# A change to a kernel

A Trainium2 kernel in Tile. Each change is traced through the code before it is run; then its result is given, and at the end why.

## The inputs

From the reference program:

~~~python
D_MODEL = 1024
BATCH = 1
SEQ = 1024
DEPTH = 1
CHUNK = 64
Q_BLOCK = 128
SB_HEADS = 8
SB_HEAD_DIM = 64
SB_WIDTH = SB_HEADS * SB_HEAD_DIM
DA_HEADS = 4
DA_HEAD_DIM = 64
DA_V_DIM = 2 * DA_HEAD_DIM
DA_QK_WIDTH = DA_HEADS * 2 * DA_HEAD_DIM
DA_V_WIDTH = DA_HEADS * DA_V_DIM
D_FF = 2816
N_SUB = 3
EPS = 1e-6
NEG = -1e30
IN_SIZES = (SB_WIDTH, SB_WIDTH, SB_WIDTH, DA_QK_WIDTH, DA_QK_WIDTH, DA_V_WIDTH, D_MODEL, D_MODEL)
IN_WIDTH = sum(IN_SIZES)
IN_SPLITS = tuple(int(v) for v in np.cumsum(IN_SIZES)[:-1])
kernel_name = "hybrid_stickbreak_diffattn_macaron_block"
_drawn_inputs = setup_inputs
def setup_inputs(seed: int = 0) -> dict:
    key = jax.random.key(seed)
    ks = jax.random.split(key, 24)
    f32 = jnp.float32
    def dense(k, shape, fan_in):
        return jax.random.normal(k, shape, f32) * fan_in ** -0.5
    L, D, F = DEPTH, D_MODEL, D_FF
    return {
        "x": jax.random.normal(ks[0], (BATCH, SEQ, D), f32),
        "c": jax.random.normal(ks[1], (BATCH, D), f32),
        "w_ada": dense(ks[2], (L, D, N_SUB * 3 * D), D),
        "b_ada": 0.01 * jax.random.normal(ks[3], (L, N_SUB * 3 * D), f32),
        "norm_pre": 1.0 + 0.05 * jax.random.normal(ks[4], (L, N_SUB, D), f32),
        "norm_post": 1.0 + 0.05 * jax.random.normal(ks[5], (L, N_SUB, D), f32),
        "ffn1_w_gate": dense(ks[6], (L, D, F), D),
        "ffn1_w_up": dense(ks[7], (L, D, F), D),
        "ffn1_w_down": dense(ks[8], (L, F, D), F),
        "w_in": dense(ks[9], (L, D, IN_WIDTH), D),
        "da_lambda_q1": 0.1 * jax.random.normal(ks[10], (L, DA_HEAD_DIM), f32),
        "da_lambda_k1": 0.1 * jax.random.normal(ks[11], (L, DA_HEAD_DIM), f32),
        "da_lambda_q2": 0.1 * jax.random.normal(ks[12], (L, DA_HEAD_DIM), f32),
        "da_lambda_k2": 0.1 * jax.random.normal(ks[13], (L, DA_HEAD_DIM), f32),
        "da_subln": 1.0 + 0.05 * jax.random.normal(ks[14], (L, DA_V_DIM), f32),
        "w_branch_sb": dense(ks[15], (L, SB_WIDTH, D), SB_WIDTH),
        "w_branch_da": dense(ks[16], (L, DA_V_WIDTH, D), DA_V_WIDTH),
        "w_out": dense(ks[17], (L, D, D), D),
        "ffn2_w_gate": dense(ks[18], (L, D, F), D),
        "ffn2_w_up": dense(ks[19], (L, D, F), D),
        "ffn2_w_down": dense(ks[20], (L, F, D), F),
    }
def setup_inputs(seed=0):
    import zlib
    import numpy as np
    out = dict(_drawn_inputs(seed))
    spreads = {}
    factors = {'b_ada': 3.752,
     'da_lambda_q1': 198.08,
     'da_subln': 3.326,
     'da_lambda_q2': 40.2,
     'da_lambda_k2': 8.0}
    for name, (base, spread) in spreads.items():
        noise = np.random.default_rng([zlib.crc32(name.encode()), seed]).standard_normal(out[name].shape)
        drawn = base * np.exp(spread * noise) if base else spread * noise
        out[name] = __import__('jax').numpy.asarray(drawn.astype(out[name].dtype))
    for name, factor in factors.items():
        out[name] = (out[name] * factor).astype(out[name].dtype)
    return out
~~~

## The kernel

This version passes the check below. Parts that the changes do not touch are left out, as marked.

~~~python
import math
from contextlib import ExitStack
import numpy as np
import concourse.bacc as bacc
import concourse.bass as bass
import concourse.tile as tile
from concourse import mybir
from concourse.bass_utils import run_bass_kernel_spmd
from concourse.masks import make_identity
F32 = mybir.dt.float32
F32R = mybir.dt.float32r
BF16 = mybir.dt.bfloat16
AF = mybir.ActivationFunctionType
ALU = mybir.AluOpType
PSUM = bass.MemoryType.PSUM
DRAM = bass.MemoryType.DRAM
P = 128
D = 1024
S = 1024
NK = D // P
NT = S // P
HALF = 512
DFF = 2816
NFF = DFF // P
EPS = 1e-6
NEG = -1e30
DA_HEADS = 4
HD = 64
LAMBDA_INIT = 0.8 - 0.6 * math.exp(-0.3 * 0)
NPAIR = NFF // 2
ROWS = 4
QT = 13
NFIRST = 3
STEPS = ((6, 8, 10), (0, 3, 6, 9), (1, 3, 5, 7), (2, 6, 9), (2, 5, 8), (4, 6, 8))
STG = 6
SB = 6
WIDE = 4
EXP_LN_TABLE = 6
SCALE = 1.0 / math.sqrt(HD)
def build(ctx, tc, A, out):
    nc = tc.nc
    V, ACT, PE, POOL, SP = nc.vector, nc.scalar, nc.tensor, nc.gpsimd, nc.sync
    const = ctx.enter_context(tc.tile_pool(name="const", bufs=1))
    dram = ctx.enter_context(tc.tile_pool(name="dram", bufs=1, space=DRAM))
    upool = ctx.enter_context(tc.tile_pool(name="upool", bufs=1))
    wpool = ctx.enter_context(tc.tile_pool(name="wpool", bufs=1))
    extra = {}
    mpool = ctx.enter_context(tc.tile_pool(name="mpool", bufs=1))
    ident = const.tile([P, P], F32, name="ident")
    make_identity(nc, ident)
    ones = const.tile([P, P], F32, name="ones")
    V.memset(ones, 1.0)
    colsT = const.tile([P, 128], F32, name="colsT")
    badaT, npreT, npostT = colsT[:, :72], colsT[:, 72:96], colsT[:, 96:120]
    few = const.tile([P, 24], F32, name="few")
    eps, lnb, warm = (few[:, n:n + 1] for n in range(3))
    V.memset(eps, EPS)
    V.memset(lnb, -32.0 * math.log(2.0))
    const.tile([P, 24], F32, name="spare")
    h_dram = [dram.tile([NT, P, D], F32, name=f"h_dram{i}") for i in range(2)]
    def bank_bufs(tag):
        return {"bufs": 6} if tag == "pa" else {}
    c_dram = dram.tile([1, D], F32, name="c_dram")
    def mod_sum(w, c, col, add, scale=1.0):
        return V.tensor_tensor_reduce(out=w, in0=w, in1=c, scale=scale, scalar=add, op0=ALU.mult, op1=ALU.add, accum_out=col)
    def mod_col(mp, j, c, add, scale=None, t=None):
        if t is None:
            t = const.tile([P, NK], F32, name=f"modcol{j}")
        for k in range(NK):
            w = mp.tile([P, D], F32, name="wada", tag="row", bufs=ROWS - 1)
            SP.dma_start(w, A["wada"][j * NK + k])
            mod_sum(w, c, t[:, k:k + 1], add[:, k:k + 1], 1.0 if scale is None else scale[:, k:k + 1])
            yield
        return t
    def pre_cols(i):
        return badaT[:, (3 * i + 1) * NK:(3 * i + 2) * NK], npreT[:, i * NK:(i + 1) * NK]
    def post_cols(i):
        return badaT[:, (3 * i + 2) * NK:(3 * i + 3) * NK], npostT[:, i * NK:(i + 1) * NK]
    def prepare_pre(i):
        add, scale = pre_cols(i)
        return V.scalar_tensor_tensor(add, add, 1.0, scale, ALU.add, ALU.mult)
    def prepare_cols():
        for i in range(3):
            if i > 0:
                prepare_pre(i)
            add, scale = post_cols(i)
            V.tensor_scalar_mul(scale, scale, 1.0 if i == 1 else 0.5)
            V.tensor_mul(add, add, scale)
    def silu_c(mp):
        c = mp.tile([P, D], F32, name="csil", tag="csil")
        SP.dma_start(c, c_dram.broadcast_to([P, D]))
        return c
    def mods(mp, i, c):
        b = yield from mod_col(mp, 3 * i, c, badaT[:, 3 * i * NK:(3 * i + 1) * NK])
        a = yield from mod_col(mp, 3 * i + 1, c, *pre_cols(i))
        ab[i] = a, b
    def mod_gate(mp, i, c):
        wide = mp.tile([P, 32], F32, name=f"gcol{i}", tag="gcol", bufs=1)
        V.memset(wide, 0.0)
        yield from mod_col(mp, 3 * i + 2, c, *post_cols(i), t=wide[:, :NK])
        turned = mp.tile([P, 32], F32, name=f"grow{i}", tag="growT", bufs=1)
        V.transpose(turned, wide)
        row = dram.tile([1, D], F32, name=f"g_dram{i}")
        for b in range(4):
            SP.dma_start(row.rearrange("o (k b c) -> b (o k) c", b=4, c=32)[b], turned[32 * b:32 * b + NK])
        gates[i] = row.broadcast_to([P, D])
    ab, gates = {}, {}
    after = []
    started = []
    made = []
    def split(src, pool=None, tag="ws", bufs=4, eng=V):
        raw = wpool.tile([P, D], F32, name="raw", tag="raw", bufs=2)
        SP.dma_start(raw, src)
        h = (pool or wpool).tile([P, D], F32R, name="wsH", tag=tag + "H", bufs=bufs)
        l = (pool or wpool).tile([P, D], F32R, name="wsL", tag=tag + "L", bufs=bufs)
        made[:] = ACT.copy(h, raw).ins, eng.tensor_sub(l, raw, h.bitcast(F32)).ins
        return h, l
    def rstd_of(src, parts=1):
        junk = mpool.tile([P, D + 64], BF16, name="junk", tag="junk", bufs=1)
        ss = mpool.tile([P, 2], F32, name="ss", tag="ss", bufs=4)
# ... lines 121 to 125 left out
        sq = mpool.tile([P, 1], F32, name="sq", tag="sq", bufs=4)
        ACT.activation(sq, ss[:, 0:1], AF.Sqrt, bias=eps)
        r = mpool.tile([P, 1], F32, name="rs", tag="rs", bufs=4)
        V.reciprocal(r, sq)
        return r
    def u_tile(c, k, half):
        pool = upool if half == 0 else extra["u1"]
        return pool.tile([P, HALF], F32R, name=f"u{c}{k}_{half}", tag=f"u{c}{k}_{half}")
    U, kept = {}, {}
    def pre_norm(src, eng=V):
        r = rstd_of(src)
        if eng is ACT:
            ACT.mul(src, src, r)
        else:
            eng.tensor_scalar_mul(src, src, r)
    def modulate(mp, ps, k, half, ab, mtag="u32", bufs=3, eng=V):
        a, b = ab
        u32 = mp.tile([P, HALF], F32, name="u32", tag=mtag, bufs=bufs)
        ACT.activation(u32, ps, AF.Identity, bias=b[:, k:k + 1], scale=a[:, k:k + 1])
        H, L = u_tile("H", k, half), u_tile("L", k, half)
        V.tensor_copy(H, u32)
        eng.tensor_sub(L, u32, H.bitcast(F32))
        U[k, half] = (H, L)
    def transposed(psum, hn, k, half, tag):
        ps = psum.tile([P, HALF], F32, name="tps", tag=tag, **bank_bufs(tag))
        for q in range(4):
            PE.transpose(ps[:, q * P:(q + 1) * P], hn[4 * half + q][:, k * P:(k + 1) * P], ident)
        return ps
    def transpose_half(mp, psum, hn, half, ab, ks=range(NK), tag="gu", **kw):
        for k in ks:
            modulate(mp, transposed(psum, hn, k, half, tag), k, half, ab, **kw)
            yield
    def mm3(ps, pairs):
        n = len(pairs)
        for i, ((aH, aL), (bH, bL)) in enumerate(pairs):
            PE.matmul(ps, aH, bH, start=i == 0, stop=False)
            PE.matmul(ps, aH, bL, start=False, stop=False)
            PE.matmul(ps, aL, bH, start=False, stop=i == n - 1)
    def wproj(ps, w, half):
        H, L = w
        mm3(ps, [((H[:, k * P:(k + 1) * P], L[:, k * P:(k + 1) * P]), U[k, half]) for k in range(NK)])
    def rstds(pool, srcs):
        n = len(srcs)
        ss = pool.tile([P, 4], F32, name="ss4", tag="ss4", bufs=2)
        for j, src in enumerate(srcs):
            junk = mpool.tile([P, D + 64], BF16, name="junk", tag="junk", bufs=1)
            ACT.activation(junk[:, :D], src, AF.Square, scale=1.0 / 32.0, accum_out=ss[:, j:j + 1])
            yield
        sq = pool.tile([P, 4], F32, name="sq4", tag="sq4", bufs=2)
        ACT.activation(sq[:, :n], ss[:, :n], AF.Sqrt, bias=eps)
        r = pool.tile([P, 4], F32, name="rs4", tag="rs4", bufs=2)
        V.reciprocal(r[:, :n], sq[:, :n])
        return r
    def post_norm_tile(y, g, res, dst, parts=1, tail=False):
        r = rstd_of(y, parts)
        cuts = [slice(0, HALF), slice(HALF, D)] if tail else [slice(0, D)]
        for c in cuts:
            V.scalar_tensor_tensor(y[:, c], y[:, c], r, g[:, c], ALU.mult, ALU.mult)
        for c in cuts:
            V.tensor_add(y[:, c], y[:, c], res[:, c])
            SP.dma_start(dst[:, c], y[:, c])
    def halves(pool, src, tag, bufs, w=HALF, eng=V):
        h = pool.tile([P, w], F32R, name=tag + "H", tag=tag + "H", bufs=bufs)
        l = pool.tile([P, w], F32R, name=tag + "L", tag=tag + "L", bufs=bufs)
        n = src.shape[1]
        h, l = h[:, :n], l[:, :n]
        ACT.copy(h, src)
        eng.tensor_sub(l, src, h.bitcast(F32))
        return h, l
    def take_first(hn, q):
        return V.tensor_sub(hn[q][:, :HALF], hn[4 + q][:, :HALF], hn[q][:, :HALF])
    def half1_blocks(pools, fp, psum, hn, abi, tag, taken=None):
        a, b = abi
        def operands(pool, names):
            for n in names:
                TB[n] = [[pool.tile([P, HALF], F32R, name=f"{n}{hl}", tag=f"{n}{hl}", bufs=4) for _ in range(4)] for hl in "HL"]
        operands(pools[0], ("T2", "B22", "T1"))
        if taken is not hn:
            for q in range(4):
                take_first(hn, q)
        def tile(n):
            return fp.tile([P, HALF], F32, name=n, tag="q", bufs=QT)
        def put(n, j, t):
            h, l = TB[n]
            h, l = h[j], l[j]
            ACT.copy(h, t)
            V.tensor_sub(l, t, h.bitcast(F32))
        def block(n, k, half, scale, bias, tag):
            t = tile(n)
            ACT.activation(t, transposed(psum, hn, k, half, tag), AF.Identity, bias=bias, scale=scale)
            return t
        b22, t2, early = [], [], set()
        for j in range(4):
            t1 = block("t1", j, 0, a[:, j:j + 1], 0.0, "pa")
            b22.append(block("b22", j + 4, 1, a[:, j + 4:j + 5], b[:, j + 4:j + 5], tag))
            t2.append(tile("t2"))
            V.tensor_sub(t2[j], b22[j], t1)
            put("T2", j, t2[j])
            put("T1", j, t1)
            if j in kept:
                V.tensor_sub(t2[j], kept.pop(j), t2[j])
                early.add(j)
            yield
        yield
        operands(pools[1], ("T3", "T4"))
        for j in range(4):
            put("B22", j, b22[j])
        for j in range(4):
            if j not in early:
                H21, L21 = (t.bitcast(F32) for t in U[j + 4, 0])
                V.tensor_sub(t2[j], H21, t2[j])
                V.tensor_add(t2[j], t2[j], L21)
            put("T4", j, t2[j])
        yield
        for j in range(4):
            t3 = block("t3", j, 1, a[:, j:j + 1], b[:, j:j + 1], tag)
            V.tensor_sub(t3, b22[j], t3)
            put("T3", j, t3)
        yield
    TB = {}
    def first_half(n, j):
        return U[j, 0] if n == "B11" else U[j + 4, 0]
    def product(ps, w, bs, first, blocks=range(4)):
        H, L = w
        for k in blocks:
            ks = slice(k * P, (k + 1) * P)
            bH, bL = bs(k)
            PE.matmul(ps, H[:, ks], bH, start=first and k == 0, stop=False, skip_group_check=not first)
            PE.matmul(ps, H[:, ks], bL, start=False, stop=False, skip_group_check=not first)
            PE.matmul(ps, L[:, ks], bH, start=False, stop=k == 3, skip_group_check=not first)
    class Matrix:
        def __init__(self, fp, psum, src, gate):
            self.fp, self.psum, self.src, self.gate = fp, psum, src, gate
            self.c, self.w, self.parts = {}, None, None
        def load(self, raw=None, **kw):
            wH, wL = self.raw_halves(self.src[:, 0:2], raw, **kw)
            self.w = {"A11": (wH[:, :HALF], wL[:, :HALF]), "A12": (wH[:, HALF:], wL[:, HALF:])}
        def raw_halves(self, src, raw, **kw):
            if raw is None:
                raw = wpool.tile([P, 2, HALF], F32, name="raw", tag="raw", bufs=2)
                SP.dma_start(raw, src)
            self.r1 = raw
            return halves(wpool, raw.rearrange("p a b -> p (a b)"), "ws", 4, D, **kw)
        def sums(self, late, again, tag="s"):
            r1 = self.r1
            if again:
                pool, t = (wpool, "raw") if tag == "s" else (late, "r0")
                r1 = pool.tile([P, 2, HALF], F32, name="raw", tag=t, bufs=2)
                SP.dma_start(r1, self.src[:, 0:2])
            r2 = self.r2 = self.fp.tile([P, 2, HALF], F32, name="raw2", tag="raw2", bufs=2)
            SP.dma_start(r2, self.src[:, 2:4])
            s21 = late.tile([P, 2, HALF], F32, name="s21", tag=tag, bufs=4)
            self.s34 = s34 = late.tile([P, 2, HALF], F32, name="s34", tag=tag, bufs=4)
            V.tensor_add(s21[:, 1], r2[:, 0], r2[:, 1])
            V.tensor_sub(s21[:, 0], s21[:, 1], r1[:, 0])
            H = wpool.tile([P, D], F32R, name="wsH", tag="wsH", bufs=4)
            L = wpool.tile([P, D], F32R, name="wsL", tag="wsL", bufs=4)
# ... lines 283 to 291 left out
        def sums34(self):
            H, L = halves(wpool, self.s34.rearrange("p a b -> p (a b)"), "ws", 4, D)
            self.w["S3"], self.w["S4"] = (H[:, :HALF], L[:, :HALF]), (H[:, HALF:], L[:, HALF:])
        def last(self):
            self.w["A22"] = halves(wpool, self.r2[:, 1], "ws", 4, D)
        def q(self):
            return self.fp.tile([P, HALF], F32, name="q", tag="q", bufs=QT)
        def out(self, n, src):
            if self.gate is None:
                t = src if n != "C21" else self.q()
                ACT.activation(t, src, AF.Silu)
            else:
                t = self.gate.c[n]
                self.product = V.tensor_mul(t, src, t)
            self.c[n] = t
        def start_parts(self):
            self.bank = self.psum.tile([P, HALF], F32, name="bank", tag="pa", bufs=6)
            for k in range(4):
                product(self.bank, self.w["A11"], lambda k: first_half("B11", k), True, (k,))
                if k == 3 and not self.held:
                    self.copy11()
                yield
            tag, bufs = self.second
            b = self.psum.tile([P, HALF], F32, name="bank2", tag=tag, bufs=bufs)
            for k in range(4):
                product(b, self.w["A12"], lambda k: first_half("B21", k), True, (k,))
                if k < 3:
                    yield
            if self.c11 is None:
                self.copy11()
            V.tensor_add(self.c11, b, self.c11)
            self.out("C11", self.c11)
        def copy11(self):
            self.c11 = self.q()
            return ACT.copy(self.c11, self.bank)
        second, held, c11 = ("pb", 1), False, None
        def part(self, n=1):
            if self.parts is None:
                if self.w is None:
                    self.load()
                self.parts = self.start_parts()
            for _ in range(n):
                next(self.parts, None)
        def start(self):
            self.part(8)
        def p6(self):
            product(self.bank, self.w["S2"], block_of("T2"), False)
            self.c12 = self.q()
            ACT.copy(self.c12, self.bank)
        def p5(self):
            self.b = self.psum.tile([P, HALF], F32, name="bank2", tag="pb", bufs=1)
            product(self.b, self.w["S1"], block_of("T1"), True)
            self.c22 = self.q()
            self.copied = ACT.copy(self.c22, self.b)
        def p7(self):
            product(self.bank, self.w["S3"], block_of("T3"), False)
            self.added = V.tensor_add(self.c22, self.bank, self.c22)
            self.out("C22", self.c22)
        def p3(self):
            product(self.b, self.w["S4"], block_of("B22"), False)
            V.tensor_add(self.c12, self.b, self.c12)
            self.out("C12", self.c12)
        def p4(self):
            product(self.bank, self.w["A22"], block_of("T4"), False)
            self.out("C21", self.bank)
    def block_of(n):
        H, L = TB[n]
        return lambda k: (H[k], L[k])
    def rest(late, m, between=None):
        m.sums(late, False)
        m.sums34()
        m.last()
        if between is not None:
            between()
        m.p6()
        m.p5()
        m.p7()
        m.p3()
        m.p4()
# ... lines 371 to 399 left out
    def hidden(late, c, hs, hd):
        a11, a12, a21, a22 = hs["C11"], hs["C21"], hs["C12"], hs["C22"]
        s21 = late.tile([P, 2, HALF], F32, name="s21", tag="s", bufs=4)
        s34 = late.tile([P, 2, HALF], F32, name="s34", tag="s", bufs=4)
# ... lines 404 to 407 left out
        for n, t in (("A11", a11), ("A12", a12), ("A22", a22)):
            hd[n, c] = dram.tile([P, HALF], F32, name=f"hd_{n}_{c}_{len(hd)}")
# ... lines 410 to 412 left out
    def store_queue(c):
        return POOL if c == NPAIR - 1 else SP
    def both(hd, n0, n1, c, t):
        d = dram.tile([P, 2, HALF], F32, name=f"d_{n0}_{c}")
        hd[n0, c], hd[n1, c] = d[:, 0], d[:, 1]
        store_queue(c).dma_start(d, t)
    def down_sums(fp, late, src, c, hd):
        r1 = wpool.tile([P, 2, HALF], F32, name="raw", tag="raw", bufs=2)
        SP.dma_start(r1, src[:, 0:2])
        r2 = fp.tile([P, 2, HALF], F32, name="raw2", tag="raw2", bufs=2)
        SP.dma_start(r2, src[:, 2:4])
        t21 = late.tile([P, 2, HALF], F32, name="t21", tag="s", bufs=4)
        t34 = late.tile([P, 2, HALF], F32, name="t34", tag="s", bufs=4)
# ... lines 426 to 429 left out
        both(hd, "T2", "T1", c, t21)
        both(hd, "T3", "T4", c, t34)
    def ffn(wg, wu, wd, start, pending, steps_fn, per_pair, steps2_fn, i, res_src, dst):
        hd = {}
        with tc.tile_pool(name="ffa", bufs=1, side="left", reuse_waits="tile") as fp, \
                tc.tile_pool(name="ffa_ps", bufs=1, space=PSUM, reuse_waits="tile") as psum:
            mats = {}
            def pair(c):
                g = Matrix(fp, psum, A[wg][c], None)
                mats[c] = g, Matrix(fp, psum, A[wu][c], g)
                return mats[c]
            first = [m for c in range(NFIRST) for m in pair(c)]
            start(fp, psum, first)
            with tc.tile_pool(name="fft", bufs=1, side="left", reuse_waits="tile") as tp, ExitStack() as more:
                pools = [tp]
                later = pending(pools, fp, psum, tag="y")
                for n, m in enumerate(first):
                    m.start()
                    if n:
                        next(later)
                with tc.tile_pool(name="ffs", bufs=1, side="left", reuse_waits="tile") as sp:
                    for m in first[:2]:
                        m.sums(sp, True, "s0")
                    for m in first[:2]:
                        m.sums34()
                pools.append(more.enter_context(tc.tile_pool(name="fft2", bufs=1, side="left", reuse_waits="tile")))
                next(later)
                for m in first[:2]:
                    m.p6()
                first[0].p5()
                for _ in later:
                    pass
                yp.close()
                with tc.tile_pool(name="late", bufs=1, side="right", reuse_waits="tile") as late:
                    steps = steps_fn(late)
                    def follow(n):
                        if n % 2 and n // 2 < NFIRST - 1:
                            hidden(late, n // 2, mats[n // 2][1].c, hd)
                        if n > 1:
                            if n % 2 == 0:
                                down_sums(fp, late, A[wd][n // 2 - 1], n // 2 - 1, hd)
                            for _ in range((per_pair(n // 2) + n % 2) // 2):
                                next(steps, None)
                    rest_first(late, first, follow)
                    for c in range(NFIRST, NPAIR):
                        for second, m in enumerate(pair(c)):
                            if second:
                                down_sums(fp, late, A[wd][c], c, hd)
                            m.start()
                            def between(m=m, c=c):
                                with tc.issue_after(m.summed.ins):
                                    hidden(late, c - 1, mats[c - 1][1].c, hd)
                                    if c == NFIRST + 1:
                                        down_sums(fp, late, A[wd][NFIRST - 1], NFIRST - 1, hd)
                            rest(late, m, None if second else between)
                        for _ in range(per_pair(c)):
                            next(steps, None)
                    with tc.issue_after(mats[NPAIR - 1][1].product.ins):
                        hidden(late, NPAIR - 1, mats[NPAIR - 1][1].c, hd)
                    for _ in steps:
                        pass
        open_y()
        with tc.tile_pool(name="ffb0", bufs=1, side="left", reuse_waits="tile") as np_, \
                tc.tile_pool(name="ffb", bufs=1, side="left", reuse_waits="tile") as fp, \
                tc.tile_pool(name="nrm", bufs=1, side="left", reuse_waits="tile") as nrm, \
                tc.tile_pool(name="ffb_ps", bufs=4, space=PSUM, reuse_waits="tile") as psum:
            grow = np_.tile([P, D], F32, name="grow", tag="grow")
# ... lines 497 to 501 left out
            B = {"B11": 0, "B21": 2, "B22": 3}
            loads = []
            after[:] = [loads]
            def raw(n, c, cols=slice(0, HALF)):
                t = fp.tile([P, HALF], F32, name="stg", tag="stg", bufs=STG)[:, cols]
                loads.append(SP.dma_start(t, (A[wd][c][:, B[n]] if n in B else hd[n, c])[:, cols]))
                return t
            def mm(ps, s, t, ts, first, last, check, part=(0, 1, 2)):
                (sH, sL), (tH, tL) = s, t
                for n, (a, b) in enumerate(((sH, tH), (sH, tL), (sL, tH))):
                    if n in part:
                        PE.matmul(ps, a[:, ts], b, start=first and n == 0, stop=last and n == 2, skip_group_check=not check)
# ... lines 514 to 517 left out
            def finish(t):
                res = np_.tile([P, D], F32, name="res", tag="res", bufs=res_bufs)
                SP.dma_start(res, res_src(t))
                tail = i == 2 and t >= NT - 2
                post_norm_tile(y[t], grow, res, dst(t), 2 if tail else 1, tail)
                if i + 1 in ab:
                    pre_norm(y[t])
            def finish_all(ts):
                res, late = {}, []
                def load_res(t):
                    res[t] = np_.tile([P, D], F32, name="res", tag="res", bufs=res_bufs)
                    SP.dma_start(res[t], res_src(t))
                def moved():
                    with tc.issue_after(loads[-1].ins):
                        while late:
                            late.pop(0)()
# ... lines 534 to 555 left out
            for p, (sn, tn, bk) in enumerate((("A11", "B11", "A"), ("A12", "B21", "B"), ("S2", "T2", "A"), ("S1", "T1", "B"),
                                              ("S4", "B22", "B"), ("S3", "T3", "A"), ("A22", "T4", "A"))):
                if p in (0, 1, 3):
                    banks[bk] = [psum.tile([P, HALF], F32, name="bank" + bk, tag="p" + bk) for _ in range(4)]
# ... lines 560 to 576 left out
                        def block(c, s, t, ms=range(4), **kw):
                            for m in ms:
                                mm(bank[m], s, t, slice(m * P, (m + 1) * P), fresh and c == 0, c == NPAIR - 1, fresh, **kw)
# ... lines 580 to 599 left out
                    def ordered(c, f):
                        with ExitStack() as ahead:
                            for ins in () if c == 0 else copies[:2] if c < 3 else copies:
                                ahead.enter_context(tc.issue_after(ins))
                            return f()
                    def left(c):
                        cols = slice(0, HALF) if c < WIDE else slice(0, 256)
                        s = halves(fp, raw(sn, c, cols), "sb", SB, cols.stop)
                        return s, halves(fp, raw(tn, c), "tb", NPAIR)
                    def right(c):
                        return halves(fp, raw(sn, c, slice(256, HALF)), "sb", SB, 256)
                    def unit(c, ms, s, off):
                        ordered(max(c, 1), lambda: next(due, None))
                        for m in ms:
                            mm(bank[m], s, ts[c], slice(m * P - off, (m + 1) * P - off), False, c == NPAIR - 1, False)
# ... lines 615 to 671 left out
    def open_y():
        ypool[:] = [yp.enter_context(tc.tile_pool(name="ypool", bufs=1, side="right", reuse_waits="tile"))]
    def y_tile(t):
        return ypool[0].tile([P, D], F32, name=f"y{t}", tag=f"y{t}")
    open_y()
    xt = []
    def load_x(t):
        xt.append(y_tile(t))
        SP.dma_start(xt[t], A["x"][t * P:(t + 1) * P, :])
    def start0(fp, psum, mats):
        with tc.tile_pool(name="ff0", bufs=1, side="left", reuse_waits="tile") as sp:
            start0_(sp, fp, psum, mats)
    def start0_(sp, fp, psum, mats):
        ccol = sp.tile([P, NK], F32, name="ccol", tag="ccol")
# ... lines 686 to 693 left out
        def queue(engine, f, *args, **kw):
            with tc.issue_after(queued[engine]) if engine in queued else ExitStack():
                i = f(*args, **kw)
            queued[engine] = i.ins
            return i
        def on_v(f, *args, **kw):
            return queue("V", f, *args, **kw)
        def on_a(f, *args, **kw):
            return queue("A", f, *args, **kw)
        c = sp.tile([P, D], F32, name="csil", tag="csil")
        spread = []
        for h in range(2):
            ps = psum.tile([P, HALF], F32, name="cps", tag="pa", bufs=6)
# ... lines 707 to 709 left out
        acol = const.tile([P, NK], F32, name="acol0")
        bcol = const.tile([P, NK], F32, name="bcol0")
        ab[0] = acol, bcol
        rows, raws = {}, {}
        def load_row(j):
            rows[j] = sp.tile([P, D], F32, name="w0", tag="row", bufs=10)
            SP.dma_start(rows[j], A["wada"][j])
        def load_raw(i):
            raws[i] = sp.tile([P, 2, HALF], F32, name="raw0", tag="raw0", bufs=4)
            SP.dma_start(raws[i], mats[i].src[:, 0:2])
        for k in range(5):
            if k == 4:
# ... lines 722 to 726 left out
        def shift(k):
            return on_v(mod_sum, rows[k], c, bcol[:, k:k + 1], badaT[:, k:k + 1])
        def scale(k):
            add, mul = pre_cols(0)
            return on_v(mod_sum, rows[NK + k], c, acol[:, k:k + 1], add[:, k:k + 1], mul[:, k:k + 1])
        ss = sp.tile([P, NT], F32, name="ss8", tag="ss8")
        sq = sp.tile([P, NT], F32, name="sq8", tag="sq8")
        rs = sp.tile([P, NT], F32, name="rs8", tag="rs8")
        def square(t):
            junk = mpool.tile([P, D + 64], BF16, name="junk", tag="junk", bufs=1)
            on_a(ACT.activation, junk[:, :D], xt[t], AF.Square, scale=1.0 / 32.0, accum_out=ss[:, t:t + 1])
        def root(t0, t1):
            on_a(ACT.activation, sq[:, t0:t1], ss[:, t0:t1], AF.Sqrt, bias=eps)
        def inverse(t0, t1):
            on_v(V.reciprocal, rs[:, t0:t1], sq[:, t0:t1])
        def normed(t, engine):
            if engine is ACT:
                on_a(ACT.mul, xt[t], xt[t], rs[:, t:t + 1])
            else:
                on_v(V.tensor_scalar_mul, xt[t], xt[t], rs[:, t:t + 1])
        def weights(m, raw):
            H, L = (wpool.tile([P, D], F32R, name="ws" + n, tag="ws" + n, bufs=4) for n in "HL")
            m.r1 = raw
            m.w = {n: (H[:, i * HALF:(i + 1) * HALF], L[:, i * HALF:(i + 1) * HALF]) for i, n in enumerate(("A11", "A12"))}
            flat = raw.rearrange("p a b -> p (a b)")
            on_a(ACT.copy, H, flat)
            return lambda: on_v(V.tensor_sub, L, flat, H.bitcast(F32))
        for m in mats[1:3]:
            m.second = "pa", 6
        for m in mats[:4]:
            m.held = True
        for t in range(4):
            square(t)
# ... lines 760 to 767 left out
            else:
                normed(t, ACT)
        low = weights(mats[0], raws[0])
        shift(0)
        scale(0)
        ps = transposed(psum, xt, 0, 0, "y")
        for k in range(NK):
            pool, tag, bufs = (sp, "u32", 3) if k < 4 else (fp, "q", QT)
            u32 = pool.tile([P, HALF], F32, name="u32", tag=tag, bufs=bufs)
            on_a(ACT.activation, u32, ps, AF.Identity, bias=bcol[:, k:k + 1], scale=acol[:, k:k + 1])
            if k + 1 < NK:
                ps = transposed(psum, xt, k + 1, 0, "y")
            H, L = u_tile("H", k, 0), u_tile("L", k, 0)
            on_a(ACT.copy, H, u32)
            if k in (2, 3, 4):
                square(k + 2)
            if k == 6:
                root(4, 7)
            for m in {5: mats[:2], 6: mats[2:3]}.get(k, ()):
                on_a(m.copy11)
            if k == 7:
                inverse(4, 7)
# ... lines 790 to 802 left out
            if k < 2:
                low = weights(mats[k + 1], raws[k + 1])
            U[k, 0] = H, L
            if k >= 4:
# ... lines 807 to 814 left out
            if k == 3:
                load_raw(3)
            for i, m in enumerate(mats[:3]):
                if k < 4 and i <= k:
                    m.part(k + 1 if i == k else 1)
# ... lines 820 to 822 left out
        normed(7, V)
        low = weights(mats[3], raws[3])
        for q in (1, 2, 3, 0):
            on_v(take_first, xt, q)
        low()
        mats[3].part(4)
        started.append(queued["V"])
        SP.dma_start(c_dram, c[0:1, :])
    def start_half(fp, psum, mats):
        pass
    def pending0(pools, fp, psum, tag):
        return half1_blocks(pools, fp, psum, xt, ab[0], tag, xt)
    def steps1(mp):
        with tc.issue_after(started[0]):
            prepare_cols()
        c = silu_c(mp)
        yield from mod_gate(mp, 0, c)
        yield from mods(mp, 1, c)
        yield from mod_gate(mp, 1, c)
    def steps1b(mp):
        yield from mods(mp, 2, silu_c(mp))
    def steps2(mp):
        yield from mod_gate(mp, 2, silu_c(mp))
    def no_steps(mp):
        yield
# ... lines 848 to 852 left out
def mixer(e):
# ... lines 854 to 857 left out
    tc, nc, A, wpool, dram, U = n.tc, n.nc, n.A, n.wpool, n.dram, n.U
    V, ACT, PE, POOL, SP = nc.vector, nc.scalar, nc.tensor, nc.gpsimd, nc.sync
    split, mm3, wproj, ident = n.split, n.mm3, n.wproj, n.ident
    g_d = dram.tile([2, NK, P, S], F32, name="g_d")
    y_d = dram.tile([2, 2, 2, P, 2, HALF], F32, name="y_d")
    stack0, stack = ExitStack(), ExitStack()
    n.extra["u1"] = stack0.enter_context(tc.tile_pool(name="u1", bufs=1, side="left", reuse_waits="tile"))
    with tc.tile_pool(name="mixa", bufs=1, side="left", reuse_waits="tile") as pa, \
            tc.tile_pool(name="mix_ps", bufs=2, space=PSUM, reuse_waits="tile") as psum, stack:
        lo, hi = slice(0, HD), slice(HD, P)
        class Job:
            def __init__(self, srcs):
                self.srcs = srcs
                self.order = (0, 1)
                self.w = None
                self.it = None
            def load(self):
                if self.w is None:
                    self.w = [split(s) for s in self.srcs]
            def step(self):
                if self.it is None:
                    self.load()
                    self.it = self.run()
                return next(self.it, self) is not self
            def product(self, ps, pairs):
                n = len(pairs)
                for i, ((aH, aL), (bH, bL)) in enumerate(pairs):
                    PE.matmul(ps, aH, bH, start=i == 0, stop=False)
                    yield
                    PE.matmul(ps, aH, bL, start=False, stop=False)
                    yield
                    PE.matmul(ps, aL, bH, start=False, stop=i == n - 1)
                    if i < n - 1:
                        yield
            def columns(self, half):
                ps = psum.tile([P, HALF], F32, name="pps", tag="gu")
                H, L = self.w[0]
                yield from self.product(ps, [((H[:, k * P:(k + 1) * P], L[:, k * P:(k + 1) * P]), U[k, half]) for k in range(NK)])
                return ps
            def run(self):
                for half in self.order:
                    yield from self.half(half)
                    yield
        class QJob(Job):
            def __init__(self, block, scale):
                super().__init__([A["win"][block]])
                self.scale = scale
            def half(self, half):
                if half == 0:
                    self.out = pa.tile([P, 2, S], F32R, name="q", tag="q", bufs=2)
                q = self.out
                sl = slice(half * HALF, (half + 1) * HALF)
                ps = yield from self.columns(half)
                for i, (rh, rl) in enumerate(((lo, hi), (hi, lo))):
                    ACT.mul(q[rh, i, sl], ps[rh], self.scale)
                    V.scalar_tensor_tensor(q[rl, i, sl], ps[rh], self.scale, q[rh, i, sl].bitcast(F32), ALU.mult, ALU.subtract)
        class KJob(Job):
            def __init__(self, block):
                super().__init__([A["win"][block]])
            def half(self, half):
                if half == 0:
                    self.out = (pa.tile([P, 2, S], F32R, name="kd", tag="kd", bufs=2),
                                pa.tile([P, 2, S], F32R, name="kl", tag="kl", bufs=2))
                kd, kl = self.out
                sl = slice(half * HALF, (half + 1) * HALF)
                ps = yield from self.columns(half)
                for i, (rh, rl) in enumerate(((lo, hi), (hi, lo))):
                    ACT.copy(kd[rh, i, sl], ps[rh])
                    V.tensor_sub(kl[rh, i, sl], ps[rh], kd[rh, i, sl].bitcast(F32))
                    POOL.tensor_copy(kd[rl, i, sl], kd[rh, i, sl])
                    POOL.tensor_copy(kl[rl, i, sl], kl[rh, i, sl])
        class GateJob(Job):
            def __init__(self, gi, c):
                super().__init__([A["win"][24 + gi * 8 + c]])
                self.dst = g_d[gi, c]
            def half(self, half):
                ps = yield from self.columns(half)
                gt = pa.tile([P, HALF], F32, name="gt", tag="gt", bufs=2)
                ACT.copy(gt, ps)
                SP.dma_start(self.dst[:, half * HALF:(half + 1) * HALF], gt)
        class VJob(Job):
            def __init__(self, branch, c):
                super().__init__([A["wv"][branch, c, kh] for kh in range(2)])
                self.sb = branch == 0
            def half(self, half):
                if half == 0:
                    self.out = pa.tile([P, NT, 4, 2, HD] if self.sb else [P, NT, 2, 256], F32R, name="v", tag="v")
                v = self.out
                for t in range(4 * half, 4 * half + 4):
                    ts = slice((t % 4) * P, (t % 4 + 1) * P)
                    ps = psum.tile([P, HALF], F32, name="vps", tag="z", bufs=3)[:, :256]
# ... lines 949 to 956 left out
                    H, L = (v[:, t, :, 0], v[:, t, :, 1]) if self.sb else (v[:, t, 0], v[:, t, 1])
# ... lines 958 to 967 left out
        def advance(n):
            if n > 0 and keep[0]:
                with tc.issue_after(last_pe[0].ins):
                    advance_(n)
            else:
                advance_(n)
        def advance_(n):
            for _ in range(n):
                while jobs:
                    for j in jobs[:2]:
                        j.load()
                    if jobs[0].step():
                        done[0] += 1
                        break
                    jobs.pop(0)
        def qk(q, k, i, qb, c0, c1):
            z = psum.tile([P, HALF], F32, name="z", tag="z", bufs=3)[:, :c1 - c0]
            qs = slice(qb * P, (qb + 1) * P)
            kd, kl = k
            PE.matmul(z, q[:, i, qs], kd[:, i, c0:c1], start=True, stop=False)
            last_pe[0] = PE.matmul(z, q[:, i, qs], kl[:, i, c0:c1], start=False, stop=True)
            return z
        def pieces(qb):
            L = (qb + 1) * P
            return L, [(c0, min(c0 + HALF, L)) for c0 in range(0, L, HALF)]
        hook = [None]
        def av(w0, w1, j, fill):
            def transpose(g):
                ps = psum.tile([P, 2, 256], F32, name="trp", tag="tr", bufs=2)
# ... lines 997 to 1002 left out
                tH = mp.tile([P, 2, 256], F32R, name="tH", tag="tH", bufs=3)
                tL = mp.tile([P, 2, 256], F32R, name="tL", tag="tL", bufs=3)
# ... lines 1005 to 1008 left out
            def group(low, g, t):
                for i in range(2):
                    kb = 2 * g + i
                    half = kb == 2 * j + 1
                    qs = slice(P, 256) if half else slice(0, 256)
                    mms(low, kb, t[:, i, :P] if half else t[:, i], qs, kb == 2 * j and not low, kb == 1 and low == 1)
            def hooked():
                if hook[0] is not None:
                    hook[0]()
                    hook[0] = None
# ... lines 1019 to 1034 left out
        def run_av(it, mms):
            try:
                it.send(mms)
            except StopIteration:
                pass
        def y_dst(branch, k, rows, j):
            return y_d[branch, j // 2, k // 2, rows, k % 2, (j % 2) * 256:(j % 2 + 1) * 256]
        def sb_weights(hp, par, j, q, k, fill):
            ws = []
            for qb in (2 * j, 2 * j + 1):
                L, cuts = pieces(qb)
                be = mp.tile([P, S], F32, name="be", tag="wa", bufs=4)
                f = mp.tile([P, S], F32, name="f", tag="wb", bufs=2)
# ... lines 1048 to 1063 left out
        def sb_out(hp, par, j, it, vt, fill):
            h = 2 * hp + par
            pav = psum.tile([P, HALF], F32, name="pav", tag="av", bufs=1)
            def mms(low, kb, w, qs, first, last):
                PE.matmul(pav[:, qs], vt[:, kb, h % 4].rearrange("p a d -> p (a d)"), w, start=first, stop=last)
            run_av(it, mms)
            y = mp.tile([P, 256], F32, name="ysb", tag="y32", bufs=2)
            ACT.copy(y[:HD], pav[hi, :256])
            V.tensor_add(y[:HD], pav[lo, :256], y[:HD])
            SP.dma_start(y_dst(0, hp, (lo, hi)[par], j), y[:HD])
        def da_weights(h, j, q, k, fill):
            slope = 2.0 ** (-8.0 * (h + 1) / DA_HEADS)
            ws = []
            for qb in (2 * j, 2 * j + 1):
                L, cuts = pieces(qb)
                es, rs = [], []
                for m in range(2):
                    ex = mp.tile([P, S], F32, name="ex", tag="wa" if m == 0 else "wb", bufs=4 if m == 0 else 2)
                    mx = mp.tile([P, 2], F32, name="mx", tag="mx", bufs=4)
# ... lines 1083 to 1087 left out
                    nm = mp.tile([P, 1], F32, name="nm", tag="nm", bufs=4)
# ... lines 1089 to 1091 left out
                    sm = mp.tile([P, 1], F32, name="sm", tag="sm", bufs=4)
                    ACT.activation(ex[:, :L], ex[:, :L], AF.Exp, bias=nm, scale=slope, accum_out=sm)
                    r = mp.tile([P, 1], F32, name="r", tag="r", bufs=4)
# ... lines 1095 to 1097 left out
                r2 = mp.tile([P, 1], F32, name="r2", tag="r2", bufs=4)
# ... lines 1099 to 1103 left out
        def da_out(h, j, it, vt, fill):
            pav = psum.tile([P, HALF], F32, name="pav", tag="av", bufs=1)
            o = pav[:, :256]
            def mms(low, kb, w, qs, first, last):
                cs = slice((h % 2) * P, (h % 2 + 1) * P)
                last_pe[0] = PE.matmul(o[:, qs], vt[:, kb, 0, cs], w, start=first, stop=last)
                if not low:
                    PE.matmul(o[:, qs], vt[:, kb, 1, cs], w, start=False, stop=False)
            run_av(it, mms)
            ms = mp.tile([P, 280], F32, name="ms", tag="ms", bufs=1)[:, :256]
            y = mp.tile([P, 256], F32, name="yda", tag="y32", bufs=2)
# ... lines 1115 to 1117 left out
            pn = psum.tile([P, HALF], F32, name="pn", tag="z", bufs=3)[:, :256]
            PE.matmul(pn, n.ones, ms, start=True, stop=True)
            V.tensor_scalar(ms, pn, 1.0 / P, EPS, ALU.mult, ALU.add)
            ln = mp.tile([P, 256], F32, name="ln", tag="ln", bufs=1)
# ... lines 1122 to 1129 left out
        def qk_jobs(u):
            if u < 4:
                return QJob(u, SCALE), KJob(4 + u)
            h = u - 4
            slope = 2.0 ** (-8.0 * (h + 1) / DA_HEADS)
            return QJob(12 + h, SCALE / slope), KJob(16 + h)
        cur = qk_jobs(0)
        vjob = VJob(0, 0)
        first = [cur[0], cur[1], vjob]
# ... lines 1139 to 1150 left out
        mp = stack.enter_context(tc.tile_pool(name="mixb", bufs=1, side="right", reuse_waits="tile"))
        identb = mp.tile([P, P], BF16, name="identb")
        V.tensor_copy(identb, ident)
        mask_sb = mp.tile([P, P], BF16, name="mask_sb")
        SP.dma_start(mask_sb, A["mask_sb"])
        dist = mp.tile([P, S], F32, name="dist")
        SP.dma_start(dist, A["dist"])
        subT = mp.tile([P, 16], F32, name="subT")[:, :1]
        SP.dma_start(subT, A["subT"])
        subs = mp.tile([P, 1], F32, name="subs")
        V.tensor_scalar_mul(subs, subT, 1.0 - LAMBDA_INIT)
        lam = mp.tile([P, 1], F32, name="lam")
        e2 = []
        for i in range(2):
            lq = mp.tile([P, HD], F32, name=f"lq{i}", tag="lq", bufs=2)
            SP.dma_start(lq, A[f"lq{i + 1}"].broadcast_to([P, HD]))
            lk = mp.tile([P, HD], F32, name=f"lk{i}", tag="lk", bufs=2)
            SP.dma_start(lk, A[f"lk{i + 1}"].broadcast_to([P, HD]))
            V.tensor_mul(lq, lq, lk)
            d = mp.tile([P, 1], F32, name=f"ld{i}")
            V.reduce_sum(d, lq, axis=mybir.AxisListType.X)
            ex = mp.tile([P, 1], F32, name=f"le{i}")
# ... lines 1173 to 1182 left out
        for u in range(8):
# ... lines 1184 to 1204 left out
            def fill(n):
                seen[0] += n * wt[si]
                advance(max(0, min(total, int(total * seen[0] / points)) - done[0]))
            q, k = cur[0].out, cur[1].out
            if u == 7:
                y0 = [pa.tile([P, 2, 2, HALF], F32, name="y0", tag=t, bufs=2) for t in ("q", "kd")]
# ... lines 1211 to 1254 left out
        def y_halves(src, br, kp):
            row = []
            for i in range(2):
                H, L = n.u_tile("H", br * 4 + kp * 2 + i, 1), n.u_tile("L", br * 4 + kp * 2 + i, 1)
                ACT.copy(H, src[:, i])
                V.tensor_sub(L, src[:, i], H.bitcast(F32))
                row.append((H, L))
            return row
        ys0 = [[x for kp in range(2) for x in y_halves(y0[br][:, kp], br, kp)] for br in range(2)]
    n.open_y()
    with stack0, tc.tile_pool(name="mrg", bufs=1, side="left", reuse_waits="tile") as mp, \
            tc.tile_pool(name="mrg_ps", bufs=4, space=PSUM, reuse_waits="tile") as psum:
        hn = []
        grow = mp.tile([P, D], F32, name="grow1", tag="grow")
        SP.dma_start(grow, n.gates[1])
        for half in range(2):
# ... lines 1271 to 1276 left out
            with behind:
                for br in range(2 * half):
                    row = []
                    for kp in range(2):
                        raw = mp.tile([P, 2, HALF], F32, name="yraw", tag="yraw", bufs=2)
# ... lines 1282 to 1285 left out
            for c2 in range(NK // 2):
                wb = [split(A[w][c2]) for w in ("wbs", "wbd")]
                for ci in range(2):
                    c = 2 * c2 + ci
                    parts = []
                    for br in range(2):
                        wH, wL = wb[br]
                        gt = mp.tile([P, HALF], F32, name="gt2", tag="gt2", bufs=4)
# ... lines 1294 to 1296 left out
                        ps = psum.tile([P, HALF], F32, name="bps", tag="gu")
# ... lines 1298 to 1302 left out
                    mH = mp.tile([P, HALF], F32R, name="mH", tag=f"mH{c}")
                    mL = mp.tile([P, HALF], F32R, name="mL", tag=f"mL{c}")
# ... lines 1305 to 1308 left out
            for q in range(2):
# ... lines 1310 to 1315 left out
                for t in range(4):
                    ts = slice(t * P, (t + 1) * P)
                    ps = psum.tile([P, HALF], F32, name="ops", tag="y")
# ... lines 1319 to 1322 left out
                    if q == 1:
                        tt = 4 * half + t
                        res = mp.tile([P, D], F32, name="res2", tag="res2", bufs=2)
# ... lines 1326 to 1340 left out
    def cols(w, n):
        k, m = w.shape
        return f(w.reshape(k // P, P, m // n, n).transpose(2, 1, 0, 3).reshape(m // n, P, (k // P) * n))
# ... lines 1344 to 1366 left out
def kernel(**inputs):
# ... lines 1368 to 1370 left out
    A = {}
    for name, a in arrays.items():
        A[name] = nc.dram_tensor("in_" + name, a.shape, mybir.dt.from_np(a.dtype), kind="ExternalInput").ap()
    o = nc.dram_tensor("out_0", (S, D), F32, kind="ExternalOutput").ap()
# ... lines 1375 to 1380 left out
~~~

## The check

Each version is built for the chip and then run in the instruction-level simulator with its race detector on. The run must end, and the outputs must be finite and agree with the reference within bounds. A version can fail by a data race, a semaphore race, a deadlock, NaN or inf, wrong values, a read of memory that it has not written, or a refusal by the build. The simulator fills memory that was never written with NaN and refuses most reads of bytes that still belong to an earlier tile. Tile gives a tile its slot at its first write; tiles of one tag take their slots in the order in which the code first writes them, while other ready work may be reordered; a deadlock over slots is found when the kernel is built.

## Change 1, to the kernel above

~~~diff
--- before.py
+++ after.py
@@ -228,14 +228,19 @@
             yield
         yield
         operands(pools[1], ("T3", "T4"))
+        if 0 in early:
+            put("T4", 0, t2[0])
         for j in range(4):
             put("B22", j, b22[j])
+        if early:
+            yield
         for j in range(4):
             if j not in early:
                 H21, L21 = (t.bitcast(F32) for t in U[j + 4, 0])
                 V.tensor_sub(t2[j], H21, t2[j])
                 V.tensor_add(t2[j], t2[j], L21)
-            put("T4", j, t2[j])
+            if j > 0 or j not in early:
+                put("T4", j, t2[j])
         yield
         for j in range(4):
             t3 = block("t3", j, 1, a[:, j:j + 1], b[:, j:j + 1], tag)
@@ -319,12 +324,16 @@
                     yield
             if self.c11 is None:
                 self.copy11()
+            if self.later == "add":
+                yield
             V.tensor_add(self.c11, b, self.c11)
+            if self.later == "out":
+                yield
             self.out("C11", self.c11)
         def copy11(self):
             self.c11 = self.q()
             return ACT.copy(self.c11, self.bank)
-        second, held, c11 = ("pb", 1), False, None
+        second, held, c11, later = ("pb", 1), False, None, None
         def part(self, n=1):
             if self.parts is None:
                 if self.w is None:
@@ -444,7 +453,8 @@
                 pools = [tp]
                 later = pending(pools, fp, psum, tag="y")
                 for n, m in enumerate(first):
-                    m.start()
+                    with tc.issue_after(started[0]) if m.later else ExitStack():
+                        m.start()
                     if n:
                         next(later)
                 with tc.tile_pool(name="ffs", bufs=1, side="left", reuse_waits="tile") as sp:
@@ -457,6 +467,8 @@
                 for m in first[:2]:
                     m.p6()
                 first[0].p5()
+                with tc.issue_after(first[0].copied.ins) if start is start0 else ExitStack():
+                    next(later)
                 for _ in later:
                     pass
                 yp.close()
@@ -755,6 +767,8 @@
             m.second = "pa", 6
         for m in mats[:4]:
             m.held = True
+        for m, later in zip(mats, ("add", "out", "add")):
+            m.later = later
         for t in range(4):
             square(t)
             root(t, t + 1)
@@ -825,6 +839,7 @@
         for q in (1, 2, 3, 0):
             on_v(take_first, xt, q)
         low()
+        on_a(ACT.activation, warm, eps, AF.Silu)
         mats[3].part(4)
         started.append(queued["V"])
         SP.dma_start(c_dram, c[0:1, :])
~~~

### Trace

1. The hunks, in order.
 - `half1_blocks`: `put("T4", 0, t2[0])` moves ahead of the B22 puts, a yield is added when `early` is non-empty, and T4[0] is not put again. Touches tags `T4H`/`T4L` (4 slots each) and `q` (QT = 13).
 - `start_parts`: a yield before the C11 add (`later == "add"`) or before `out` (`later == "out"`). Touches `q`, `pa` and `pb`.
 - `Matrix`: a class default `later = None`.
 - `ffn`: `m.start()` runs under `issue_after(started[0])` when `m.later` is set.
 - `ffn`: an extra `next(later)` after `first[0].p5()`, under an ACT edge if `start is start0`.
 - `start0_`: mats 0, 1, 2 get "add", "out", "add".
 - `start0_`: a Silu of `eps` into `warm`.

2. Generator counts: can `next(later)` raise StopIteration? With `early` empty, `half1_blocks` yields 4 + 1 + 1 + 1 = 7 times. Calls: n = 1..5 give 5, one after `fft2` opens, one after `p5`: 7. The seventh lands on the final yield and the `for` finishes. With `early` there are 8 yields for the same 7 calls, and the loop runs the T3 part. Without `early`, the B22 and T4 puts all run in call six, as before, and T3 comes in call seven right after `p5`, as before. No exhaustion here. The second ffn's generator is not printed in full at its call.

3. Part counts. `start_parts` reaches 4 yields in the A11 loop, 3 in the A12 loop, and its eighth step did the add and out. In `start0_`, for k = 0..3, mats[0] takes 1+1+1+1, mats[1] takes 2+1+1, mats[2] takes 3+1: four each. The steps for k ≥ 4 are in lines left out. If they give four more, the eighth stops at the new yield; if fewer, `m.start()`'s `part(8)` still covers what remains, at most 9 steps with 4 already taken. So every deferred add and `out` is done by `m.start()`.

4. Is `gate.c["C11"]` present when mats[1] multiplies? mats[1] runs `t = self.gate.c[n]` after its yield, in its own `start()` at n = 1 on the eight-step count. mats[0].start() at n = 0 has by then run `V.tensor_add(self.c11, b, self.c11)`, the Silu and `self.c[n] = t`. mats[3] needs mats[2].c: mats[2].start() is n = 2, mats[3] finishes at n = 3. The name is set in time. `c11` itself exists: `on_a(m.copy11)` at k = 5 for mats 0 and 1, and k = 6 for mats 2.

5. PSUM `pa`, 6 slots. At the end of `start0_`: banks of m0, m1, m2, m3, the second bank of m1 (its add is not deferred, so it frees) and the second bank of m2 (held until n = 2). m3's bank is at worst the sixth. The first t1 transpose, at n = 1, takes m1's freed second bank. n = 2: m2's add frees another, then t1_1. n = 3: t1_2. n = 4: m4's bank makes five, t1_3 the sixth. n = 5: t1_3 is read out, and m5's bank takes the sixth. `pb`, 1 slot: m0's second bank is held until its add at n = 0; m3 is the next printed writer, at n = 3. Neither tag wraps into a cycle.

6. Does `issue_after(started[0])` form a cycle? `started.append(queued["V"])` records mats[3]'s L subtraction. The new edges run from the later adds and multiplies on V to it. That subtraction needs `raws[3]`, H and a `wsL` slot; mats 0..3 use exactly 4. None of it reads c11 or awaits a second bank. The list is filled before `ffn` indexes it, since `start(...)` runs first, and in the second ffn `m.later` is None. No cycle.

7. `q`, 13 slots, is the sharp question: t2[1..3] now live past `p6` and `p5`. `kept` is filled in a left-out line; u32 for k = 4..7 is drawn from tag `q`, which fits four kept tiles. Before `fft2`, the peak is at j = 3 (n = 4): C11 of mats 0, 2, 4 (3), b22 and t2 for j = 0..2 (6), kept[3] (1), then t1, b22, t2: 13. m5's c11 follows t1_3 and kept[3], which are free by then.
 At `p5`: C11 ×3, b22 ×4 (needed for T3), t2[1..3], c12 of first[0] and first[1], c22 of first[0]: 3 + 4 + 3 + 2 + 1 = 13. The early T4[0] put released t2[0], which would have been the fourteenth. It fits exactly.

8. Does the ACT edge close a loop with those 13? T4[1..3]'s `ACT.copy` wait for `first[0].copied`, the c22 copy. That copy needs a slot: releases come from t1_3's puts, kept[3], m5's multiply and T4[0]'s put, all traced before and without that edge. It also needs `pb`, freed by m5's add, and S1/T1, made earlier. T4[0] needs pool `fft2`, whose space waits for `ffs` tiles read by `sums34`, which also come earlier. Next, t3_0 takes a slot released by T4[1], which follows c22. The order is linear, so no deadlock. If `kept` held only some of 0..3, including 0, the count of t2 tiles would be the same.

9. Are T4 and B22 read before they are written? `p6` reads T2 and `p5` reads T1, both put in the first loop. The printed T4 reader is `p4`; `rest_first`, left out, runs after `for _ in later`. Each T4[j] is put once: 0 early, 1..3 later. In the non-early case `j > 0 or j not in early` still puts 0. The value of t2[0] when put early is already the kept difference, as t2[0] was subtracted from `kept.pop(j)` in the first loop; the T2 put read the earlier value, and Tile orders that overwrite.

10. The Silu: `warm` is few[:, 2:3] and `eps` few[:, 0:1], set by memset, so the read is of written bytes. SBUF [P,1] operands with Silu are legal on ScalarE, and the value is not read in printed lines. The Trainium skill's page "ScalarE: Activation LUTs" says a function outside the loaded set gives wrong results without a fault, and that the compiler back end normally inserts the load before every activation that needs it, so an extra Silu only moves a load. As an ACT entry it is chained by `on_a` after earlier ones, and mats[3].part(4), with `held`, adds only matmuls.

11. Other orders: the deferred adds take one PSUM input (`b`) and one SBUF, which respects the rule on the skill's PSUM page that VectorE takes at most one tensor input from PSUM. The held banks m0..m2 keep accumulating into their own bank; the deferral touches only the second ones, so no zero region is shared. `start is start0` compares a closure name bound before `ffn` is called; the call is left out, and a mismatch would only drop a scheduling edge.

12. Weighing: the riskiest new access is the c22 copy into `q` while t2[1..3] are live; the count reaches 13 of 13, and `if 0 in early: put("T4", 0, t2[0])` is the line that closes it. The remaining doubt is in left-out lines of `start0_`, `sums` and `rest_first`. The forecast is a pass.

Verdict before the run: it passes the check (chance of passing: 86 in 100).

### Result

The version passed the check.

## Why change 1 passed

A near version deadlocked:

~~~text
DeadlockException: Deadlock detected!
Tile raw_1063 (needed by I-1064, InstDMACopy from kernel.py::427) is waiting for a slot of tag 'raw' (without tag= or offset=, a tile's tag is its name) of pool 'wpool' (bufs=2); all of that tag's slots are held by raw_859, raw_997.
Tile q_754 (needed by I-755, InstTensorCopy from kernel.py::351) is waiting for a slot of tag 'q' (without tag= or offset=, a tile's tag is its name) of pool 'ffa' (bufs=13); all of that tag's slots are held by b22_474, b22_497, b22_535, b22_592, q_347, q_374, q_568, q_725, q_739, t2_481, t2_504, t2_542, t2_599.
[cut]
~~~

From that version to this one:

~~~diff
--- before.py
+++ after.py
@@ -229,6 +229,10 @@
         yield
         operands(pools[1], ("T3", "T4"))
+        if 0 in early:
+            put("T4", 0, t2[0])
         for j in range(4):
             put("B22", j, b22[j])
+        if early:
+            yield
         for j in range(4):
             if j not in early:
@@ -236,7 +240,6 @@
                 V.tensor_sub(t2[j], H21, t2[j])
                 V.tensor_add(t2[j], t2[j], L21)
-            if j == 0:
-                yield
-            put("T4", j, t2[j])
+            if j > 0 or j not in early:
+                put("T4", j, t2[j])
         yield
         for j in range(4):
@@ -465,5 +468,5 @@
                     m.p6()
                 first[0].p5()
-                with tc.issue_after(first[0].copied.ins):
+                with tc.issue_after(first[0].copied.ins) if start is start0 else ExitStack():
                     next(later)
                 for _ in later:
~~~

The tightest place is tag `q`, with QT = 13, when `first[0].p5()` first writes its c22. Live then are three C11 tiles, four b22 (kept for T3), the t2 tiles, and two c12 tiles from `p6`. With all four t2 that is 3 + 4 + 4 + 2 = 13, and c22 would be a fourteenth.

The near version shows that state. The holders of `q` are four b22, four t2 and five named q, and `q_754` waits for an InstTensorCopy at line 351, which by the hunks' line numbers is `self.copied = ACT.copy(self.c22, self.b)`. There the yield stood before the first `put("T4", j, t2[j])`, so every T4 put came in the `next(later)` after `p5`, under `tc.issue_after(first[0].copied.ins)`. Those ACT copies waited for the c22 copy, and the c22 copy waited for a t2 slot that only they could free. The wait of `raw_1063` is likely downstream.

Here `if 0 in early:` / `put("T4", 0, t2[0])` precedes the new yield. t2[0] is released before `p5`, leaving 12 tiles, and c22 is the thirteenth; T4[1..3] may then follow it. With `early` empty, no new yield is taken and all T4 puts come before `p5`.

The rule, from the code and the message: an edge must not make a slot's release follow the write that needs the slot.

The trace in hindsight. The forecast was right. Step 7 decided it: 3 + 4 + 3 + 2 + 1 = 13, with t2[0] as the fourteenth. The near version's list confirms that count, since it holds the same tiles with all four t2. Step 8 follows the edge correctly and finds the release before it. 

Steps 3, 7 and 8 rest partly on left-out lines: the part calls for k ≥ 4, and the filling of `kept`, which must include 0 if it holds anything. Step 10's claim that the Silu "only moves a load" was not tested by timing. The pass settles the build's slot order and the values under the simulator; no chip run is shown.

To carry over. When a change moves a tile's last read behind an added ordering edge, count that tag's live tiles at the instruction the edge names. If that instruction needs the slot the delayed read would free, the build deadlocks.
